# A change to a kernel

A Trainium2 kernel in raw Bass. Each change is traced through the code before it is run; then its result is given, and at the end why.

## The inputs

From the reference program:

~~~python
D_MODEL = 1024
BATCH = 1
SEQ = 256
DEPTH = 2
N_META = 16
BLOCK = 128
PAD = BLOCK - N_META
ROPE_THETA = 10000.0
NORM_EPS = 1e-6
MASK_VALUE = -1e30
MLA_HEADS = 8
MLA_Q_LORA = 256
MLA_KV_LORA = 128
MLA_NOPE = 64
MLA_ROPE = 32
MLA_V = 64
MLA_QK = MLA_NOPE + MLA_ROPE
SB_HEADS = 8
SB_HEAD_DIM = 64
DIFF_HEADS = 4
DIFF_HEAD_DIM = 64
DIFF_V_DIM = 2 * DIFF_HEAD_DIM
N_BRANCHES = 3
MLA_OUT = MLA_HEADS * MLA_V
SB_OUT = SB_HEADS * SB_HEAD_DIM
DIFF_QK = DIFF_HEADS * 2 * DIFF_HEAD_DIM
DIFF_OUT = DIFF_HEADS * DIFF_V_DIM
BRANCH_WIDTH = MLA_OUT + SB_OUT + DIFF_OUT
D_FF = 4 * D_MODEL
IN_SIZES = (MLA_Q_LORA, MLA_KV_LORA, MLA_ROPE,
            SB_OUT, SB_OUT, SB_OUT,
            DIFF_QK, DIFF_QK, DIFF_OUT,
            N_BRANCHES * D_MODEL)
IN_COLS = sum(IN_SIZES)
GRID_W = 64
CTX_LEN = 256
N_MIXERS = 4
MIX_RET, MIX_NAT, MIX_POOL, MIX_SWA = 0, 1, 2, 3
N_RET = len(range(MIX_RET, DEPTH, N_MIXERS))
N_NAT = len(range(MIX_NAT, DEPTH, N_MIXERS))
def setup_inputs(seed=0):
    out = dict(first_inputs(seed))
    for name, value in second_inputs(seed + 1).items():
        if name != "x":
            out[name + "_2"] = value
    return out
def setup_inputs(seed=0):
    import zlib
    import numpy as np
    out = dict(_drawn_inputs(seed))
    spreads = {}
    factors = {'ln1_g': 2.728,
     'mla_cq_norm_g': 8.0,
     'mla_ckv_norm_g': 8.0,
     'mla_q_norm_g': 8.0,
     'mla_k_norm_g': 8.0,
     'diff_q_norm_g': 5.307,
     'diff_k_norm_g': 5.942,
     'diff_lambda': 3.595,
     'diff_out_norm_g': 5.27,
     'gate_b': 8.0,
     'b_mod_2': 8.0,
     'norm_g_2': 8.0,
     'ret_gn_g_2': 8.0,
     'nat_rpb_2': 64.0,
     'final_norm_g_2': 8.575}
    for name, (base, spread) in spreads.items():
        noise = np.random.default_rng([zlib.crc32(name.encode()), seed]).standard_normal(out[name].shape)
        drawn = base * np.exp(spread * noise) if base else spread * noise
        out[name] = jnp.asarray(drawn.astype(out[name].dtype))
    for name, factor in factors.items():
        out[name] = (out[name] * factor).astype(out[name].dtype)
    return out
~~~

## The kernel

This version passes the check below. Parts that the changes do not touch are left out, as marked.

~~~python
from contextlib import ExitStack, contextmanager
import math
import numpy as np
import concourse.bass as bass
from concourse import mybir
F32 = mybir.dt.float32
F32R = mybir.dt.float32r
ACT = mybir.ActivationFunctionType
ALU = mybir.AluOpType
AX = mybir.AxisListType.X
P = 128
D = 1024
NC = D // P
NX, NM, NCTX = 256, 16, 256
T1 = NX + NM
# ... lines 16 to 19 left out
MH, MQK, MNOPE, MROPE, MV = 8, 96, 64, 32, 64
# ... lines 21 to 34 left out
C_SBM = C_MSK + 432
C_MC = C_SBM + 384 + T1
C_MS = C_MC + T1
C_DC = C_MS + T1
C_DS = C_DC + T1
C_RS = C_DS + T1
# ... lines 41 to 45 left out
PL = 52
# ... lines 47 to 61 left out
QUERIES, KROPE, UNITS = 12, 16, 25
# ... lines 63 to 73 left out
    at = (0,) + cuts + (n,)
# ... lines 75 to 98 left out
class Lane:
# ... lines 100 to 102 left out
        self.seen = {}
    def count(self, sem):
        return self.seen.setdefault(sem.name, Count())
    def take(self, sem, n=1, lag=0):
        c = self.count(sem)
        c.add(n)
        if c.reg is not None or c.static > lag:
            self.eng.wait_ge(sem, c.value(lag))
    def settle(self, sem):
        c = self.count(sem)
        if c.reg is not None or c.static:
            self.eng.wait_ge(sem, c.value())
# ... lines 115 to 127 left out
def build_program(nc, t):
    ctx = ExitStack()
    with ctx:
# ... lines 131 to 137 left out
        def sem(name):
            return ctx.enter_context(nc.semaphore(name))
# ... lines 140 to 151 left out
        con = sb("con", C_N)
# ... lines 153 to 162 left out
        def ar(name, at, floats, dt=F32):
            assert at + floats <= AW, (name, at + floats)
            return nc.alloc_sbuf_tensor_at(name, [P, floats], dt, offset=arena0 + 4 * at)
        qm, km = ar("qm", 0, 8 * T1), ar("km", 8 * T1, 8 * T1)
        o = 16 * T1
        sbq, sbk, dfq, dfk = (ar(n, o + 4 * T1 * i, 4 * T1) for i, n in enumerate(("sbq", "sbk", "dfq", "dfk")))
        o += 16 * T1
        vm, vs, vd = (ar(n, o + 1536 * i, 1536) for i, n in enumerate(("vm", "vs", "vd")))
        o += 3 * 1536
        outs1 = o
        ohi, olo = ar("ohi", o, 12 * T1, F32R), ar("olo", o + 12 * T1, 12 * T1, F32R)
        o += 24 * T1
        wuq, wukv = ar("wuq", outs1, 2 * 768), ar("wukv", outs1 + 1536, 1024)
        cqkv = ar("cqkv", outs1 + 2560, 3 * T1)
        krope = ar("krope", outs1 + 2560 + 3 * T1, T1)
        dout, dsq = ar("dout", 16 * T1, 4 * T1), ar("dsq", 20 * T1, 4 * T1)
        att = ar("att", o, 2624)
        stick_z0, stick_z1 = ar("stick_z0", outs1 + 8 * T1, 4 * T1), ar("stick_z1", outs1 + 20 * T1, 4 * T1)
        stick_z = ((stick_z0, 0), (stick_z1, 0), (att, 1952), (stick_z0, 432))
        stick_l = (0, 1296)
        ua = outs1 + 2560 + 4 * T1
        ua += -ua % 512
        uhi, ulo = ar("uhi", ua, NC * T1, F32R), ar("ulo", ua + NC * T1, NC * T1, F32R)
        assert max(ua, 2 * FF1 * T1) == ua and ua + 2 * NC * T1 <= AW - 2 * D
        cb = ar("cb", AW - 2 * D, 2 * D)
        assert o + 2624 <= AW - 2 * D
        gates = ar("gates", 0, 16 * T1)
        gates_h = nc.alloc_sbuf_tensor_at("gates_h", [P, N_GATES_H * T1], F32, offset=xhi_at + 4 * NC * XP)
        gates_l = nc.alloc_sbuf_tensor_at("gates_l", [P, (8 - N_GATES_H) * T1], F32, offset=xhi_at + 4 * (NC * T2 + NC * XP))
        assert NC * XP + N_GATES_H * T1 <= NC * T2
        mrg = ar("mrg", 20 * T1, 4 * T1)
        mhi, mlo = ar("mhi", 26 * T1, 8 * T1, F32R), ar("mlo", 34 * T1, 8 * T1, F32R)
        assert 42 * T1 <= outs1
        hidden1 = ar("hidden1", 0, 2 * FF1 * T1, F32R)
        fhi, flo = hidden1[:, 0:FF1 * T1], hidden1[:, FF1 * T1:2 * FF1 * T1]
        hidden2 = ar("hidden2", 0, 2 * FF2 * T2, F32R)
        ghi, glo = hidden2[:, 0:FF2 * T2], hidden2[:, FF2 * T2:2 * FF2 * T2]
        qk2 = ar("qk2", 0, RH * 4 * T2)
        v2 = ar("v2", 8192, 4 * RH * RV)
        rtab = ar("rtab", 16384, R_N)
        dec = ar("dec", 19072, 4 * 256)
        prb = ar("prb", 20096, 6 * 256)
        gated = ar("gated", 20096 + 6 * 256, 512)
        rlo = ar("rlo", 0, 16 * T2, F32R)
        rhi = ar("rhi", 8192, 16 * T2, F32R)
        qn, kn = ar("qn", 0, 8 * NX), ar("kn", 2048, 8 * T2)
        vn = ar("vn", 6144, 4 * D)
        nouts = ar("nouts", 10240, 16 * NX, F32R)
        nhi, nlo = nouts[:, 0:8 * NX], nouts[:, 8 * NX:16 * NX]
        bia = ar("bia", 14336, 4 * 384 + 256)
        nsc = ar("nsc", 19072, 6 * 512)
        npt = ar("npt", 19072 + 6 * 512, 2 * 512)
        def projection_bank(i):
            return i if i < N_EARLY else 6 + i % 2
        def score_bank(g):
            return 6 if g in (1, NH - 1) else 4
        def gate_at(i):
            return (gates, i * T1) if i < 16 else (gates_h, (i - 16) * T1) if i < 16 + N_GATES_H else (gates_l, (i - 16 - N_GATES_H) * T1)
        ps = ctx.enter_context(nc.psum_tensor("ps", [P, 8 * 512], F32))
        def bank(b, lo=0, hi=512, p0=0, p1=P):
            return ps[p0:p1, b * 512 + lo:b * 512 + hi]
        landed = [sem(f"panel_landed{i}") for i in range(RAW)]
        mod_landed = [sem(f"mod_panel_landed{i}") for i in range(2)]
        bias_in = [sem(f"bias_landed{i}") for i in range(4)]
        bank_free = [sem(f"bank_evacuated{i}") for i in range(BANKS)]
        meta_front = sem("meta_tokens_in_front")
        par_in, more_in = sem("parameters_landed"), sem("x_second_half_landed")
        const_in, tables_in, small_in, up_in, ctx_in, rtab_in, out_in, bias_made = (
            sem(n) for n in ("constants_landed", "tables_landed", "x_landed", "mla_up_weights_landed", "context_landed", "retention_tables_landed", "output_stored", "bias_by_column_stored"))
        hi_split, lo_split, panel_done, tile_done, cond_in = (
            sem(n) for n in ("weights_hi_split", "weights_lo_split", "panel_products_done", "tile_inside_panel_done", "condition_landed"))
        eps_set, silu_c, mod2_ready, mod_step = (sem(n) for n in ("eps_set", "silu_c_ready", "gains_and_gates_ready", "modulation_steps"))
        acc_ready, sc_used, gate_ready = sem("squares_accumulated"), sem("attention_scores_masked"), sem("gates_ready")
        diag_ready, rs_spread = sem("inverse_rms_on_diagonals"), sem("inverse_rms_on_all_partitions")
        sq_ready, first_half_added, stat_done, root_done, rs_ready, nx_ready, nhi_ready, nlo_ready = (
            sem(n) for n in ("squares_ready", "first_half_of_last_residual_added", "square_sums_done", "roots_done", "inverse_rms_ready", "normed_ready", "normed_hi_ready", "normed_lo_ready"))
        part_d, part_hi, part_lo = (sem(n) for n in ("hidden_ready", "hidden_hi_ready", "hidden_lo_ready"))
# ... lines 240 to 247 stand in the diff
            sem("stick_" + n) for n in ("scores_copied", "log", "softplus", "suffix_sums", "exponent", "weights"))
        lam_prod, lam_ps, lam_e, do_sq, do_ps, do_rs, do_inv, do_b, do_out = (
            sem("diff_" + n) for n in ("lambda_products", "lambda_sums", "lambda_exps", "out_squares", "out_square_sums", "out_roots", "out_inverse_roots", "out_roots_broadcast", "out_normed"))
        dk_e, rope_ready, r_arg, r_e, r_s, r_p, r_o, r_vc, r_acc, r_sq, r_var, r_rs, r_gn = (
            sem("retention_" + n) for n in ("decay_exp", "rope", "decay_exponents", "decays", "scores", "decayed_scores", "out", "values_centred", "squares_added", "squares", "square_sums", "roots", "normed"))
        n_qk, n_s, n_mx, n_e, n_p, n_t, n_pt, n_o, n_hi, n_lo = (
            sem("neighbour_" + n) for n in ("projections_copied", "scores", "biased_and_row_maxima", "exps", "probs", "transposed", "transposed_copied", "out", "out_hi", "out_lo"))
        wide_free, bias_win = sem("wide_tiles_evacuated"), sem("bias_windowed")
        fin_ready = sem("output_chunk_ready")
        block = ctx.enter_context(nc.Block())
        n_panels = t["panels"].shape[0]
        def width1(layer):
            return NX if layer == DEPTH - 1 else T1
        def wait_tiles(lane):
            for b in range(BANKS):
                k = (lane.tile.static - b + BANKS - 1) // BANKS
                if k > 0:
                    lane.eng.wait_ge(bank_free[b], k)
        def wait_tile(lane, n):
            lane.eng.wait_ge(bank_free[n % BANKS], n // BANKS + 1)
        def stick_bufs(hh):
            (zt, z), l = stick_z[hh % 4], stick_l[hh % 2]
            return tuple((v[:, c:c + 416], v[0:16, c + 416:c + 432]) for v, c in ((zt, z), (att, l)))
        def sums_apart(m):
            return m < NC - 1
        def residual_tiles_of(K):
            return [(K * (m + 1) // 8 - K * m // 8, K * (m + 1) % 8 != 0) for m in range(NC)]
        @block.sync
        def _(sp):
            sp.dma_start(par[:, :], t["par"]).then_inc(par_in, 16)
            x_in = h[:, :].rearrange("p (c n) -> p c n", c=NC)[:, :, 0:T1]
            sp.dma_start(x_in[:, 0:NC // 2], t["x"][:, 0:NC // 2]).then_inc(small_in, 16)
            sp.dma_start(raw[:, 0:PW], t["panels"][0, :, :]).then_inc(landed[0], 16)
            sp.dma_start(x_in[:, NC // 2:NC], t["x"][:, NC // 2:NC]).then_inc(more_in, 16)
            for s in range(1, AHEAD):
                sp.dma_start(raw[:, s * PW:(s + 1) * PW], t["panels"][s, :, :]).then_inc(landed[s], 16)
            sp.dma_start(con[:, 0:C_ROW], t["con"][:, 0:C_ROW]).then_inc(const_in, 16)
            for s in range(AHEAD, RAW):
                sp.dma_start(raw[:, s * PW:(s + 1) * PW], t["panels"][s, :, :]).then_inc(landed[s], 16)
            sp.dma_start(con[:, C_ROW:C_N], t["con"][:, C_ROW:C_N]).then_inc(tables_in, 16)
            sp.dma_start(cb[:, :], t["cond"].broadcast_to([P, 2 * D])).then_inc(cond_in, 16)
            trips = n_panels // RAW - 1
            with sp.Fori(0, trips) as i:
                for s in range(RAW):
                    sp.wait_ge(panel_done, i * RAW + (s + 1))
                    sp.dma_start(raw[:, s * PW:(s + 1) * PW],
                                 t["panels"][bass.ds(i * RAW + (RAW + s), 1), :, :].rearrange("a p n -> p (a n)")).then_inc(landed[s], 16)
            for s in range(n_panels % RAW):
                sp.wait_ge(panel_done, trips * RAW + s + 1)
                sp.dma_start(raw[:, s * PW:(s + 1) * PW], t["panels"][(trips + 1) * RAW + s, :, :]).then_inc(landed[s], 16)
            for m in range(NC):
                sp.wait_ge(fin_ready, m + 1)
                sp.dma_start(t["out"][:, m, :], h[:, m * T2:m * T2 + NX]).then_inc(out_in, 16)
            sp.wait_ge(out_in, 16 * NC)
        @block.gpsimd
        def _(pool):
            pool.memset(eps[:, :], EPS).then_inc(eps_set, 1)
            pool.memset(steady[:, :], 1.0).then_inc(eps_set, 1)
            def meta_ahead(layer):
                pool.wait_ge(nlo_ready, (3 * layer + 2) * NC)
                for x in (xhi, xlo):
# ... lines 309 to 319 stand in the diff
            n_halves = 2 * DEPTH * MODT
            pool.wait_ge(tables_in, 16)
            def modulation(k):
                s = k % 2
                if k >= 2:
                    pool.wait_ge(mod_step, 2 * (k - 1) + (k - 2) // 4)
                pool.dma_start(modraw[:, s * MOD_W:(s + 1) * MOD_W], t["mod"][k, :, :]).then_inc(mod_landed[s], 16)
                hh = (k - n_halves) // 8 + NH + 2
                if 0 <= hh < NH and k % 8 == 7:
                    pool.dma_start(t["skew"][hh, :, :, :],
                                   t["rpb"][hh, :, :].unsqueeze(1).broadcast_to([15, GW, 127])).then_inc(bias_made, 16)
# ... lines 331 to 336 stand in the diff
            pool.wait_ge(bias_made, 16 * NH)
            pool.wait_ge(rs_ready, 2 * DEPTH + 5)
            pool.wait_ge(rtab_in, 32)
            def windowed(c):
                at = c % 2 * 768
                pool.wait_ge(bias_in[c % 2 * 2], 32 * (c // 2 + 1))
                pool.wait_ge(bias_in[c % 2 * 2 + 1], 32 * (c // 2 + 1))
                bb = bia[:, at:at + 768].rearrange("p (r j) -> p r j", r=12)
                pool.tensor_tensor(bb, bb, rtab[:, R_WIN:R_WIN + GW].unsqueeze(1).broadcast_to([P, 12, GW]), ALU.add).then_inc(bias_win, 1)
            for hh in range(NH):
                if hh >= 4 and hh % 2 == 0:
                    pool.wait_ge(n_mx, 4 * (hh // 2 - 1))
                for b in range(2):
                    src = t["skew"]
                    skewed = bass.AP(tensor=src.tensor, offset=((hh * 15 + 5 - b) * GW) * 127 + 63,
                                     ap=[[126, GW], [GW * 127, 6], [1, GW]])
                    pool.dma_start(bia[b * GW:(b + 1) * GW, (hh % 4) * 384:(hh % 4) * 384 + 384].rearrange("p (r j) -> p r j", r=6),
                                   skewed).then_inc(bias_in[hh % 4], 16)
                if hh == 3:
                    pool.wait_ge(nlo_ready, (3 * DEPTH + 5) * NC)
                    windowed(0)
                    for k in range(n_halves - MOD_LATE + 2, n_halves):
                        modulation(k)
                if hh >= 3 and hh % 2:
                    windowed(hh // 2)
        @block.tensor
        def _(pe):
            lane = Lane(pe)
            ones, ident = con[:, C_ONES:C_ONES + P], con[:, C_ID:C_ID + P]
            def three(out, w_hi, w_lo, x_hi, x_lo, start, stop):
                pe.matmul(out, w_hi, x_hi, start=start, stop=False)
                pe.matmul(out, w_hi, x_lo, start=False, stop=False)
                return pe.matmul(out, w_lo, x_hi, start=False, stop=stop)
            def both(x_hi, x_lo):
                return bass.AP(tensor=x_hi.tensor, offset=x_hi.offset, ap=[list(x_hi.ap[0]), [x_lo.offset - x_hi.offset, 2], [1, NX]])
            def apart(b, w_hi, w_lo, x_hi, x_lo, start, stop):
                if stop:
                    pe.matmul(bank(b, NX, 2 * NX), w_lo, x_hi, start=False, stop=False)
                last = pe.matmul(bank(b), w_hi, both(x_hi, x_lo), start=start, stop=stop)
                if not stop:
                    last = pe.matmul(bank(b, NX, 2 * NX), w_lo, x_hi, start=False, stop=False)
                return last
            def panel():
                s = lane.panel.slot(RAW)
                lane.panel.add()
                pe.wait_ge(lo_split, lane.panel.value())
                return (lambda u, n=P: whi[:, s * PW + u * P:s * PW + u * P + n],
                        lambda u, n=P: wlo[:, s * PW + u * P:s * PW + u * P + n])
            def new_bank():
                b, r = lane.tile.slot(BANKS), lane.tile.round(BANKS)
                if not isinstance(r, int) or r > 0:
                    pe.wait_ge(bank_free[b], r)
                lane.tile.add()
                return b
            def first_tiles(T, w, count=FIRST, middle=None, x=(xhi, xlo)):
                banks = [new_bank() for _ in range(count)]
                pans = [panel() for _ in range(count)]
                def walk(k, js):
                    xh, xl = (v[:, k * w:k * w + T] for v in x)
                    if 0 in js:
                        lane.take(nhi_ready)
                    two_sums = T == NX
                    for j in js:
                        wh, wl = pans[j]
                        if not two_sums or k == 0:
                            pe.matmul(bank(banks[j], 0, T), wh(k), xh, start=(k == 0), stop=False)
                        low = bank(banks[j], NX, 2 * NX) if two_sums else bank(banks[j], 0, T)
                        pe.matmul(low, wl(k), xh, start=False, stop=False)
# ... lines 405 to 492 left out
            def stats_last(T):
                sums_last(T)
                stay_busy(4, 7, 0)
                for i, c0 in enumerate(NORM_TILES[T]):
# ... lines 497 to 502 left out
            def fold_spread(T, diags=rs):
                for i, c0 in enumerate(NORM_TILES[T]):
# ... lines 505 to 552 left out
            def up(x):
                lane.take(low_out)
                lane.take(up_in, 32)
                wv = wukv[:, :].rearrange("p (h d) -> p h d", h=MH)[:, :, MNOPE:P]
                for i in range(2 * MH + 3):
                    b = new_bank()
                    if i < MH:
                        for k in range(2):
                            last = pe.matmul(bank(b, 0, T1, 0, MQK), wuq[:, k * 768 + i * MQK:k * 768 + (i + 1) * MQK],
                                             cqkv[:, k * T1:(k + 1) * T1], start=(k == 0), stop=(k == 1))
                    elif i < 2 * MH:
                        hh = i - MH
                        last = pe.matmul(bank(b, 0, T1, 0, MNOPE), wukv[:, hh * P:hh * P + MNOPE], cqkv[:, 2 * T1:3 * T1], start=True, stop=True)
                    else:
                        c0, n = QT[i - 2 * MH]
# ... lines 568 to 571 left out
            def units():
# ... lines 573 to 580 left out
                us = ([(dfq, i, 0, P) for i in range(4)] + [(qm, i, 0, MQK) for i in range(MH)] + [(dfk, i, 0, P) for i in range(4)] + [(krope, 0, MNOPE, MQK)]
                      + [(km, i, 0, MNOPE) for i in range(MH)])
# ... lines 583 to 585 left out
                for u, (tens, i, p0, p1) in enumerate(us):
                    lane.take(u_sq)
                    if u < QUERIES:
                        for t, (c0, n) in enumerate(QT):
                            z, at = (C_ROW2 + 31, Q_AT + query_roots_at(2 * i, True)[t]) if p1 == P else (C_ONES, Q_AT + query_roots_at(i, False)[t])
                            last = pe.matmul(bank(7, at, at + 2, 0, n), sq[0:p1, (u % 3) * T1 + c0:(u % 3) * T1 + c0 + n], con[0:p1, z:z + 2], start=True, stop=True)
                    elif u != KROPE:
                        n = u - QUERIES - (u > KROPE)
                        lane.take(u_rs, lag=2)
                        if n == 1:
                            lane.take(q_rs)
                        for r0, r1 in ((0, 64), (64, P)) if p1 == P else ((0, MQK),):
                            last = pe.matmul(bank(6 + n % 2, 0, T1, r0, r1), con[r0:r1, C_ONES:C_ONES + r1 - r0], sq[r0:r1, (u % 3) * T1:(u % 3 + 1) * T1], start=True, stop=True)
                    lane.take(u_x)
                    if p1 != MNOPE:
                        perm = (C_P128 if p1 == P else C_P96) + p0
                        lane.take(u_rot, lag=2)
                        last = pe.matmul(bank(4 + u % 2, 0, T1, p0, p1), con[p0:p1, perm:perm + p1 - p0], tens[p0:p1, i * T1:(i + 1) * T1], start=True, stop=True)
                    last.then_inc(u_ps, 1)
                    if u in UNIT_FILL[1:]:
                        filler(UNIT_FILL.index(u))
                lane.settle(u_rot)
                return filler
            def scores(b, q, k, w0, p0, rows):
                def s(c0, n, k0, kn_, out0):
                    return pe.matmul(bank(b, out0, out0 + kn_, 0, n), q[p0:p0 + rows, w0 + c0:w0 + c0 + n], k[p0:p0 + rows, w0 + k0:w0 + k0 + kn_], start=True, stop=True)
# ... lines 612 to 615 left out
            def score_pair(w0):
                for c0, n, k0, kn_, out0 in ((0, 128, 0, 128, 0), (0, 128, 256, 16, 128), (128, 128, 0, 272, 144), (256, 16, 256, 16, 416)):
                    for a in range(2):
                        p0 = 64 * a
                        last = pe.matmul(bank(4 + a, out0, out0 + kn_, 0, n), dfq[p0:p0 + 64, w0 + c0:w0 + c0 + n], dfk[p0:p0 + 64, w0 + k0:w0 + k0 + kn_], start=True, stop=True)
# ... lines 621 to 631 left out
            def values(b, v, v0, dv, p0, pt, out0=0):
                def out(lo, hi):
                    return bank(b, out0 + lo, out0 + hi, p0, p0 + dv)
# ... lines 635 to 639 left out
            for layer in range(DEPTH):
# ... lines 641 to 662 left out
                lane.take(u_out, 6)
                scores(4, qm, km, 0, 0, MQK)
                scores(5, qm, km, T1, 0, MQK)
                for n in range(len(UNIT_FILL), 16):
                    filler(n)
                lane.take(u_out, 6)
                def stick_scores(hh):
                    p0, w0 = 64 * (hh % 2), hh // 2 * T1
                    if hh:
                        lane.take(z_ready)
                    for c0, n, out0 in ((0, 128, 0), (128, 128, 272), (256, 16, 416)):
                        last = pe.matmul(bank(4, out0, out0 + T1 - c0, 0, n), sbk[p0:p0 + 64, w0 + c0:w0 + c0 + n], sbq[p0:p0 + 64, w0 + c0:w0 + T1], start=True, stop=True)
# ... lines 675 to 682 left out
                for hh in range(MH):
# ... lines 684 to 690 left out
                    if hh + 2 < MH:
                        scores(4 + hh % 2, qm, km, (hh + 2) * T1, 0, MQK)
                    elif hh == MH - 1:
# ... lines 694 to 697 left out
                latent_values(MH // 2 - 1)
                stick_scores(1)
                lane.count(sc_used).add(MH)
# ... lines 701 to 706 left out
                for hh in range(SH):
# ... lines 708 to 725 left out
                    if hh % 2:
                        lane.take(stick_ready, 2)
                        b, pair = new_bank(), (stick_bufs(hh - 1)[0], z)
                        for i in range(3):
                            for j in range(2):
                                p0, v0, w_ = 64 * j, (hh - 1 + j) * 64, pair[j]
                                if i == 0:
                                    last = pe.matmul(bank(b, 0, 272, p0, p0 + 64), vs[:, v0:v0 + 64], w_[0][:, 0:272], start=True, stop=False)
                                elif i == 1:
                                    last = pe.matmul(bank(b, 128, 272, p0, p0 + 64), vs[:, 512 + v0:512 + v0 + 64], w_[0][:, 272:416], start=False, stop=False)
                                else:
                                    last = pe.matmul(bank(b, 256, 272, p0, p0 + 64), vs[0:16, 1024 + v0:1024 + v0 + 64], w_[1], start=False, stop=True)
# ... lines 738 to 781 left out
            def block2():
# ... lines 783 to 789 left out
                def ret_scores(r):
                    for i, (kt, q0) in enumerate(((0, 0), (1, 0), (2, 0), (3, 0), (2, NX), (3, NX))):
# ... lines 792 to 848 left out
                def nat_scores(g):
# ... lines 850 to 855 left out
                    for j in range(2):
                        p0 = 64 * j
                        pe.matmul(bank(score_bank(g) + j), qn[p0:p0 + 64, c * NX + tt * P:c * NX + (tt + 1) * P], kn[p0:p0 + 64, c * T2:(c + 1) * T2], start=True, stop=True).then_inc(n_s, 1)
# ... lines 859 to 897 left out
        def _(act):
# ... lines 899 to 926 left out
            def col(tens, i, w, n):
                return tens[:, i * w:i * w + n] if isinstance(i, int) else tens[:, bass.ds(i * w, n)]
            def evacuated():
                act.wait_ge(bank_free[lane.tile.slot(BANKS)], lane.tile.round(BANKS) + 1)
            def squares(m, T):
# ... lines 932 to 961 left out
            def residual(K, T, norm_=None, gain=None, fold=False, dst=xhi):
                norm_ = T if norm_ is None else norm_
                for m, (ends, inside) in enumerate(residual_tiles_of(K)):
# ... lines 965 to 977 left out
                    elif norm_:
# ... lines 979 to 981 left out
                        squares(m, norm_)
# ... lines 983 to 995 left out
            for m in range(NC):
                squares(m, T1)
# ... lines 998 to 1006 left out
            for layer in range(DEPTH):
# ... lines 1008 to 1024 left out
                for i in range(2 * MH + 3):
                    lane.take(up_done)
                    b = lane.tile.slot(BANKS)
                    if i % 2 == 0:
                        if i < MH:
                            act.activation(qm[0:MQK, i * T1:(i + 1) * T1], bank(b, 0, T1, 0, MQK), ACT.Copy).then_inc(bank_free[b], 1)
                        elif i < 2 * MH:
                            j = i - MH
                            act.activation(km[0:MNOPE, j * T1:(j + 1) * T1], bank(b, 0, T1, 0, MNOPE), ACT.Copy).then_inc(bank_free[b], 1)
                        else:
                            j = i - 2 * MH
# ... lines 1036 to 1046 left out
                def filler(n):
# ... lines 1048 to 1058 left out
                    else:
                        for j, (c0, m) in enumerate(QT):
# ... lines 1061 to 1064 left out
                made = ([first + 4 + i for i in range(4)] + [first + 8 + up_tile(i) for i in range(MH)] + [first + 8 + up_tile(f) + 1 for f in UP_FILL] + [first + 3]
                        + [first + 8 + up_tile(i) for i in range(MH, 2 * MH)])
                L = layer * PL
                src = ([(dfq, i, 0, P, L + P_DQ) for i in range(4)] + [(qm, i, 0, MQK, L + P_MQ) for i in range(MH)] + [(dfk, i, 0, P, L + P_DK) for i in range(4)]
                       + [(krope, 0, MNOPE, MQK, L + P_MK)] + [(km, i, 0, MNOPE, L + P_MK) for i in range(MH)])
                def key_root(v):
                    n = v - QUERIES - (v > KROPE)
                    rows, width = (P, 64) if v < KROPE else (MQK, MQK)
                    if n == 1:
                        wait_tile(lane, made[KROPE - 1])
                    lane.take(u_out, lag=2)
                    act.activation((rs, modprod)[n % 2][0:rows, 0:T1], bank(6 + n % 2, 0, T1, 0, rows), ACT.Sqrt, bias=eps[0:rows, 0:1], scale=1.0 / width).then_inc(u_rs, 1)
                def query_roots():
                    for c0, n, rows, c in ((0, 16, P, C_RS + 1), (16, 8, 16, C_RS + 1), (24, 32, P, C_RS), (56, 16, 16, C_RS)):
                        last = act.activation(sm[0:rows, QR + c0:QR + c0 + n], bank(7, Q_AT + c0, Q_AT + c0 + n, 0, rows), ACT.Sqrt, bias=con[0:rows, c:c + 1])
                    last.then_inc(q_rs, 1)
                def squares_of(u):
                    tens, i, p0, p1, g = src[u]
                    c0 = (u % 3) * T1
                    if u in (KROPE + 1, KROPE + 2):
                        act.activation(sq[MNOPE:MQK, c0:c0 + T1], sq[MNOPE:MQK, (KROPE % 3) * T1:(KROPE % 3 + 1) * T1], ACT.Copy)
                    wait_tile(lane, made[u])
                    act.activation(sq[p0:p1, c0:c0 + T1], tens[p0:p1, i * T1:(i + 1) * T1], ACT.Square).then_inc(u_sq, 1)
# ... lines 1088 to 1091 left out
                for u in range(UNITS + 2):
                    if u < UNITS:
                        lane.take(u_sq)
                    if u >= 2:
                        lane.take(u_ps)
                        if u - 2 == QUERIES - 1:
                            query_roots()
                        elif u - 2 >= QUERIES and u - 2 != KROPE:
                            key_root(u - 2)
                    if u + 1 < UNITS:
                        squares_of(u + 1)
                    if u < UNITS:
                        tens, i, p0, p1, g = src[u]
                        x = tens[p0:p1, i * T1:(i + 1) * T1]
                        act.activation(x, x, ACT.Identity, scale=par[p0:p1, g:g + 1]).then_inc(u_x, 1)
# ... lines 1107 to 1116 left out
                def exps(at, a):
                    lane.take(sm_ready)
                    for i, (c0, n, rows) in enumerate(((0, 144, 128), (144, 272, 128), (416, 16, 16))):
# ... lines 1120 to 1123 left out
                def gate():
# ... lines 1125 to 1128 left out
                    tens, at = gate_at(i)
                    act.activation(tens[:, at:at + T], bank(b, 0, T), ACT.Identity, bias=par[:, g + i:g + i + 1]).then_inc(bank_free[b], 1)
# ... lines 1131 to 1143 left out
                for hh in range(MH):
                    if hh + 1 < MH:
# ... lines 1146 to 1173 left out
                pair_hi(MH // 2 - 1)
# ... lines 1175 to 1210 left out
                def sigmoids(mp):
# ... lines 1212 to 1214 left out
                    for m in (2 * mp, 2 * mp + 1):
                        tens, at = gate_at(2 * NC + m)
                        last = act.activation(tens[:, at:at + T], tens[:, at:at + T], ACT.Sigmoid)
# ... lines 1218 to 1460 left out
        def _(dve):
            lane = Lane(dve)
            def step(ins):
                ins.then_inc(dstep, 1)
                lane.take(dstep)
# ... lines 1466 to 1491 left out
            def col(tens, i, w, n):
                return tens[:, i * w:i * w + n] if isinstance(i, int) else tens[:, bass.ds(i * w, n)]
            def own(b):
                dve.wait_ge(bank_free[b], lane.tile.round(BANKS) + 1)
            def inverse_roots(T):
                for b, i0, n in NORM_PARTS[T]:
                    lane.count(stat_done).add()
                    lane.take(root_done)
                    dve.reciprocal(sm[:, 52 + i0:52 + i0 + n], sm[:, 48 + i0:48 + i0 + n]).then_inc(dstep if i0 + n < len(NORM_TILES[T]) else rs_ready, 1)
                    lane.take(dstep if i0 + n < len(NORM_TILES[T]) else rs_ready)
# ... lines 1502 to 1545 left out
            def mod_half():
                j = mod_count.slot(4)
                half, m = j % 2, j // 2
                landed, done = lane.count(mod_landed[half]), lane.count(mod_step)
# ... lines 1550 to 1553 left out
                for s in range(2):
                    w = modraw[:, half * MOD_W:(half + 1) * MOD_W]
                    if done.reg is not None or done.static > 1:
                        dve.wait_ge(mod_step, done.value(1))
# ... lines 1558 to 1561 left out
                    done.add(1)
                if j == 3:
# ... lines 1564 to 1568 left out
                    done.add(1)
# ... lines 1570 to 1573 left out
            def residual(K, T, update, norm_=None, mod=None, between=None, gain=None, dst=(xhi, xlo)):
# ... lines 1575 to 1577 left out
                for m, (ends, inside) in enumerate(residual_tiles_of(K)):
# ... lines 1579 to 1635 left out
            def softmax_masked(b, at, a, head, diff=False):
                lane.take(s_ready)
                for (c0, n, rows), q, done in zip(TILES3, query_roots_at(head, diff), (None, dstep, sc_used)):
                    masked = dve.scalar_tensor_tensor(att[0:rows, at + c0:at + c0 + n], bank(b, c0, c0 + n, 0, rows), sm[0:rows, QR + q:QR + q + 1], con[0:rows, C_MSK + c0:C_MSK + c0 + n],
                                                      ALU.mult, ALU.add)
                    if done:
                        masked.then_inc(done, 1)
                lane.take(dstep)
                for i, (c0, n, rows) in enumerate(TILES3):
# ... lines 1645 to 1651 left out
            def copy(dst, b, scale=None, p0=0, p1=P, n=T1):
                if scale is None:
                    dve.tensor_copy(dst, bank(b, 0, n, p0, p1)).then_inc(bank_free[b], 1)
                else:
                    dve.tensor_scalar(dst, bank(b, 0, n, p0, p1), scale, None, ALU.mult).then_inc(bank_free[b], 1)
# ... lines 1657 to 1671 left out
            for layer in range(DEPTH):
# ... lines 1673 to 1683 left out
                T = width1(layer)
                for i in range(NC):
                    def rooted():
                        b = lane.tile.slot(BANKS)
                        dst, p0, p1 = ((cqkv[:, i * T1:(i + 1) * T1], 0, P) if i < 3 else (krope[MNOPE:MQK, :], MNOPE, MQK) if i == 3
                                       else (dfq[:, (i - 4) * T1:(i - 3) * T1], 0, P))
                        dve.tensor_tensor(dst, bank(b, 0, T1, p0, p1), modprod[p0:p1, 0:T1], ALU.mult).then_inc(bank_free[b], 1)
                    if i:
                        next_panel(rooted)
                    else:
                        next_panel()
                        lane.take(rs_spread, len(NORM_TILES[T1]))
                        step(dve.tensor_copy(modprod[:, 0:T1], bank(5, 0, T1)))
                        rooted()
                    lane.tile.add()
                    if i in NORMED_IN_FIRST:
                        normed_x(NORMED_IN_FIRST[i])
                    if i - 1 in NORMED_IN_FIRST:
                        normed_lo(NORMED_IN_FIRST[i - 1])
                    if i == 4:
                        if layer == 0:
                            dve.wait_ge(tables_in, 16)
                        lane.take(low_rs)
                        dve.reciprocal(rs[0:2, 0:T1], rs[0:2, 0:T1]).then_inc(low_inv, 1)
                    elif i == 6:
                        lane.take(low_b)
                        for c in range(3):
                            g = L + (P_CQ + c if c < 2 else P_CKV)
                            v_ = cqkv[:, c * T1:(c + 1) * T1]
                            last = dve.scalar_tensor_tensor(v_, v_, par[:, g:g + 1], bank(6 + c // 2, 0, T1), ALU.mult, ALU.mult)
                        last.then_inc(low_out, 1)
                for i in range(2 * MH + 3):
                    lane.take(up_done)
                    b = lane.tile.slot(BANKS)
                    if i % 2:
                        if i < MH:
                            copy(qm[0:MQK, i * T1:(i + 1) * T1], b, None, 0, MQK)
                        elif i < 2 * MH:
                            copy(km[0:MNOPE, (i - MH) * T1:(i - MH + 1) * T1], b, None, 0, MNOPE)
                        else:
                            j = i - 2 * MH
                            n = QT[j][1]
                            copy(vm[0:n, j * 512:(j + 1) * 512], b, None, 0, n, 512)
                    lane.tile.add()
                    if i in UP_FILL:
                        next_panel()
                        j = UP_FILL.index(i)
                        b = lane.tile.slot(BANKS)
                        dve.tensor_tensor(dfk[:, j * T1:(j + 1) * T1], bank(b, 0, T1), modprod[:, 0:T1], ALU.mult).then_inc(bank_free[b], 1)
                        lane.tile.add()
                    if i - 4 in NORMED_IN_UP:
                        normed_lo(NORMED_IN_UP[i - 4])
                    if i in NORMED_IN_UP:
                        normed_x(NORMED_IN_UP[i])
                lane.take(nlo_ready, 2)
                lp = L + P_LAM
                lam2 = par[0:64, lp:lp + 4].rearrange("p (a b) -> p a b", b=2)
                dve.tensor_tensor(sm[0:64, 40:42], lam2[:, :, 0:1].rearrange("p a b -> p (a b)"), lam2[:, :, 1:2].rearrange("p a b -> p (a b)"), ALU.mult).then_inc(lam_prod, 1)
                def filler(n):
                    lane.panel.add()
                    split()
                    if n < 8:
                        lane.tile.add()
                    elif n % 4 == 3:
                        lane.tile.add(len(QT))
                src = ([(dfq, i, 0, P) for i in range(4)] + [(qm, i, 0, MQK) for i in range(MH)] + [(dfk, i, 0, P) for i in range(4)] + [(krope, 0, MNOPE, MQK)]
                       + [(km, i, 0, MQK) for i in range(MH)])
                def turned(u):
# ... lines 1752 to 1763 stand in the diff
                    x = tens[0:p1, i * T1:(i + 1) * T1]
                    root = (rs, modprod)[(v - QUERIES - (v > KROPE)) % 2][0:p1, 0:T1]
                    lane.take(u_rs)
                    step(dve.reciprocal(root, root))
                    dve.tensor_tensor(x, x, root, ALU.mult).then_inc(u_out, 1)
                for u in range(UNITS + 2):
                    if u < UNITS:
                        lane.take(u_ps)
                        if u <= KROPE:
                            turned(u)
                    if u == KROPE:
                        dve.tensor_copy(km[MNOPE:MQK, :].rearrange("p (h n) -> p h n", h=MH), krope[MNOPE:MQK, :].unsqueeze(1).broadcast_to([MROPE, MH, T1])).then_inc(kr_ready, 1)
                        lane.take(kr_ready)
                    if u - 2 == QUERIES - 1:
                        lane.take(q_rs)
                        dve.reciprocal(sm[:, QR:QR + 16], sm[:, QR:QR + 16])
                        dve.reciprocal(sm[0:16, QR + 16:QR + 24], sm[0:16, QR + 16:QR + 24])
                        dve.reciprocal(sm[:, QR + 24:QR + 56], sm[:, QR + 24:QR + 56])
                        dve.reciprocal(sm[0:16, QR + 56:QR + 72], sm[0:16, QR + 56:QR + 72]).then_inc(q_inv, 1)
                        lane.take(q_inv)
                    elif u - 2 >= QUERIES and u - 2 != KROPE:
                        normed(u - 2)
                    if u - UNIT_LAG in UNIT_FILL:
                        filler(UNIT_FILL.index(u - UNIT_LAG))
                step(dve.memset(sm[:, 12:24], 1.0))
                def pair_lo(c):
                    b = lane.tile.slot(BANKS)
                    lane.take(ohi_ready)
                    dve.tensor_tensor(olo[:, c * T1:(c + 1) * T1], bank(b, 0, T1), ohi[:, c * T1:(c + 1) * T1].bitcast(F32), ALU.subtract).then_inc(bank_free[b], 1)
                    lane.tile.add()
                def stick_pair_lo(c):
                    b = lane.tile.slot(BANKS)
                    lane.take(ohi_ready)
                    if T == T1:
                        at = c * T1 + NX
                        dve.tensor_tensor(olo[:, at:at + NM], bank(b, 0, NM), ohi[:, at:at + NM].bitcast(F32), ALU.subtract)
                    at = c * T1
                    dve.tensor_tensor(olo[:, at:at + NX], bank(b, NM, T1), ohi[:, at:at + NX].bitcast(F32), ALU.subtract).then_inc(bank_free[b], 1)
                    lane.tile.add()
                def latent_probs(hh):
                    a = hh % 3
                    softmax_scales(a)
                    for i, (c0, n, rows) in enumerate(TILES3):
                        v = att[0:rows, a * 432 + c0:a * 432 + c0 + n]
                        last = dve.tensor_scalar(v, v, sm[0:rows, 24 + 3 * a + i:25 + 3 * a + i], None, ALU.mult)
                    last.then_inc(p_ready, 1)
                def latent_lo(c):
                    lane.tile.add(2)
                    pair_lo(c)
                softmax_masked(4, 0, 0, 0)
                softmax_masked(5, 432, 1, 1)
                filler(14)
                latent_probs(0)
                filler(15)
                for hh in range(MH):
                    if 0 < hh < MH - 1:
                        softmax_masked(4 + (hh + 1) % 2, (hh + 1) % 3 * 432, (hh + 1) % 3, hh + 1)
                    if hh >= 3 and hh % 2:
                        latent_lo(hh // 2 - 1)
                    if hh + 1 < MH:
                        latent_probs(hh + 1)
                    lane.take(pt_ready)
                    if hh and hh % 2 == 0:
                        lane.take(o_ready)
                    pt = PT + (hh % 2) * 656
                    dve.tensor_copy(att[0:16, pt + 384:pt + 656], bank(7, 0, 272, 0, 16)).then_inc(ptm_ready, 1)
                    if hh:
# ... lines 1831 to 1850 left out
                latent_lo(MH // 2 - 1)
# ... lines 1852 to 1875 left out
                for hh in range(DH):
# ... lines 1877 to 1882 left out
                    for i, (c0, n, rows) in enumerate(TILES3):
# ... lines 1884 to 1886 left out
                    for i, (c0, n, rows) in enumerate(TILES3):
# ... lines 1888 to 1907 left out
                def branch(mp, br):
                    def products():
                        for j in range(2):
                            tens, at = gate_at(br * NC + 2 * mp + j)
                            b, gate = lane.tile.slot(BANKS, j), tens[:, at:at + T]
# ... lines 1913 to 1919 left out
                    next_panel(products)
                    lane.tile.add(2)
                    wait_tiles(lane)
                    if br:
                        for j in range(2):
                            tens, at = gate_at(br * NC + 2 * mp + j)
                            dst = mrg[:, (mp % 2 * 2 + j) * T1:(mp % 2 * 2 + j) * T1 + T]
                            ins = dve.tensor_tensor(dst, dst, tens[:, at:at + T], ALU.add)
# ... lines 1928 to 2054 left out
            def block2():
# ... lines 2056 to 2074 left out
                def rope(hd):
# ... lines 2076 to 2080 left out
                    dve.tensor_tensor(t1, x2, si, ALU.mult).then_inc(dstep, 1)
                    dve.tensor_tensor(t2_, x1, si, ALU.mult).then_inc(dstep, 1)
                    lane.take(dstep, 2)
                    dve.tensor_tensor(x1, x1, co, ALU.mult).then_inc(dstep, 1)
                    dve.tensor_tensor(x2, x2, co, ALU.mult).then_inc(dstep, 1)
                    lane.take(dstep, 2)
# ... lines 2087 to 2267 left out
def constants():
    con = np.zeros((P, C_N), np.float32)
# ... lines 2270 to 2273 left out
    con[0, C_RS2], con[1, C_RS2] = 1.0 / 256, 1.0 / P
    con[:, C_RS], con[:, C_RS + 1] = EPS * MQK, EPS * 64
    p96 = np.zeros((P, P))
    for i in range(MROPE // 2):
        a, b = MNOPE + i, MNOPE + MROPE // 2 + i
# ... lines 2279 to 2299 left out
    for d, cc, cs_, rows in ((MROPE, C_MC, C_MS, [MNOPE]), (64, C_DC, C_DS, [0, 64])):
# ... lines 2301 to 2303 left out
        con[:, cc:cc + T1] = 1.0
        for r in rows:
            con[r:r + d, cc:cc + T1] = np.concatenate([c, c])
# ... lines 2307 to 2330 left out
def all_panels(a):
    out = []
    for l in range(DEPTH):
# ... lines 2334 to 2337 left out
        rope[:, MNOPE:MNOPE + MROPE] = kr
# ... lines 2339 to 2358 left out
def parameters(a):
    par = np.zeros((P, P_N), np.float32)
    for l in range(DEPTH):
# ... lines 2362 to 2366 left out
        par[:MQK, o + P_MQ] = a["mla_q_norm_g"][l]
        par[:MQK, o + P_MK] = a["mla_k_norm_g"][l]
# ... lines 2369 to 2383 left out
    con, rt = constants()
# ... lines 2385 to 2408 left out
~~~

## The check

Each version is built for the chip and then run in the instruction-level simulator with its race detector on. The run must end, and the outputs must be finite and agree with the reference within bounds. A version can fail by a data race, a semaphore race, a deadlock, NaN or inf, wrong values, a read of memory that it has not written, or a refusal by the build. The simulator fills memory that was never written with NaN and refuses most reads of bytes that still belong to an earlier tile. The race detector takes semaphore waits and drains, with what follows from them, as order. Queue order serves between TensorE's matmuls and transposes, except in the row-tile case below; on another engine it does not order a compute instruction's write after an earlier compute instruction's read, whatever the distance. It also counts as data races, when nothing orders them, two engines on one PSUM bank and 32-partition quadrant, reads included; two matmuls from different row tiles of one tiling mode into one bank and quadrant; and two Pool instructions in which different Q7 cores both read or both write the same 16 partitions, the cores being counted from each operand's start partition. A wait on an engine's compute instruction covers its earlier compute instructions. Most reads of SBUF or PSUM bytes last written under another tensor's name are refused, padding included.

## Change 1, to the kernel above

~~~diff
--- before.py
+++ after.py
@@ -240,8 +240,8 @@
         dstep, astep = sem("dve_step"), sem("act_step")
         low_sq, low_ps, low_rs, low_inv, low_b, low_out, up_done, kr_ready = (
             sem("low_rank_" + n) for n in ("squares", "square_sums", "roots", "inverse_roots", "roots_broadcast", "normed", "up_products", "rope_key_copied"))
-        u_sq, u_x, u_ps, u_rot, u_rs, q_rs, q_inv, u_out = (
-            sem("head_norm_" + n) for n in ("squares", "gained", "products", "rotation_read", "key_roots", "query_roots", "query_inverse_roots", "done"))
+        u_sq, u_x, u_ps, u_rot, u_cos, u_rs, q_rs, q_inv, u_out = (
+            sem("head_norm_" + n) for n in ("squares", "gained", "products", "rotation_read", "times_cosine", "key_roots", "query_roots", "query_inverse_roots", "done"))
         s_ready, sm_ready, e_ready, p_ready, pt_ready, ptc_ready, ptm_ready, o_ready, ohi_ready, olo_ready = (
             sem("attention_" + n) for n in ("scores", "row_maxima", "exps", "probs", "transposed", "transposed_copied", "meta_transposed_copied", "out", "out_hi", "out_lo"))
         z_ready, ln_ready, soft_ready, cum_ready, arg_ready, stick_ready = (
@@ -309,11 +309,18 @@
                     v = x[:, 0:NC * XP].rearrange("p (c n) -> p c n", c=NC)
                     last = pool.tensor_copy(v[:, :, 0:NM], v[:, :, T1:XP].bitcast(F32))
                 last.then_inc(meta_front, 1)
+            def times_cosine(layer):
+                us = [(dfq, i, 0, P) for i in range(4)] + [(qm, i, 0, MQK) for i in range(MH)] + [(dfk, i, 0, P) for i in range(4)]
+                for u, (tens, i, p0, p1) in enumerate(us):
+                    pool.wait_ge(u_ps, layer * UNITS + u + 1)
+                    x, cc = tens[p0:p1, i * T1:(i + 1) * T1], C_DC if p1 == P else C_MC
+                    pool.tensor_tensor(x, x, con[p0:p1, cc:cc + T1], ALU.mult).then_inc(u_cos, 1)
             def merged_lo(layer, m):
                 T, at = width1(layer), (m % 4) * T1
                 pool.wait_ge(part_hi, layer * (NC + FF1) + m + 1)
                 pool.tensor_tensor(mlo[:, m * T1:m * T1 + T], mrg[:, at:at + T], mhi[:, m * T1:m * T1 + T].bitcast(F32), ALU.subtract).then_inc(part_lo, 1)
             meta_ahead(0)
+            times_cosine(0)
             for m in range(NC):
                 merged_lo(0, m)
             first_layer_halves = 16
@@ -331,6 +338,7 @@
             for k in range(n_halves - MOD_LATE + 2):
                 if k == first_layer_halves + 2:
                     meta_ahead(1)
+                    times_cosine(1)
                     for m in range(NC):
                         merged_lo(1, m)
                 modulation(k)
@@ -1752,12 +1760,13 @@
                     tens, i, p0, p1 = src[u]
                     a = u % 2
                     x = tens[p0:p1, i * T1:(i + 1) * T1]
-                    cc, ss = (C_DC, C_DS) if p1 == P else (C_MC, C_MS)
+                    ss = C_DS if p1 == P else C_MS
                     rot = tmp[p0:p1, a * T2:a * T2 + T1]
                     dve.tensor_tensor(rot, bank(4 + a, 0, T1, p0, p1), con[p0:p1, ss:ss + T1], ALU.mult).then_inc(u_rot, 1)
-                    dve.tensor_tensor(x, x, con[p0:p1, cc:cc + T1], ALU.mult).then_inc(dstep, 1)
+                    if u == KROPE:
+                        dve.tensor_tensor(x, x, con[p0:p1, C_MC:C_MC + T1], ALU.mult).then_inc(dstep, 1)
                     lane.take(u_rot)
-                    lane.take(dstep)
+                    lane.take(dstep if u == KROPE else u_cos)
                     step(dve.tensor_tensor(x, x, rot, ALU.add))
                 def normed(v):
                     tens, i, p0, p1 = src[v]
~~~

### Trace

1. Hunks in order.
 - Semaphore list: adds `u_cos` ("head_norm_times_cosine") between `u_rot` and `u_rs`, with the name string at the same place.
 - Pool: new `times_cosine(layer)`, 16 in-place multiplies of `dfq` (4), `qm` (8, rows 0 to 95) and `dfk` (4) by `con` columns `C_DC` or `C_MC`. Each waits on `u_ps` and increments `u_cos`. It is called after `meta_ahead(0)`.
 - Pool: `times_cosine(1)` is called after `meta_ahead(1)`, at k = 18.
 - DVE `turned(u)`: the cosine multiply stays only for `u == KROPE`; otherwise the wait on `dstep` becomes a wait on `u_cos`.

2. Semaphore tuple. Nine targets (`u_sq, u_x, u_ps, u_rot, u_cos, u_rs, q_rs, q_inv, u_out`) meet nine strings. The printed semaphore groups come to well under half of the 256 that the Trainium skill gives per core, even with a handful for `RAW` and `BANKS`. Nothing is short.

3. Unit numbering. The Pool list is 4 + 8 + 4 = 16 entries, u = 0..15, in the order of the PE's `us` and the DVE's `src`. `KROPE` is 16 and `UNITS` is 25 = 4+8+4+1+8. The PE issues one `last.then_inc(u_ps, 1)` per unit, 25 per layer. Layer 0: u = 0 waits 1, u = 7 waits 8, u = 15 waits 16. Layer 1: u = 0 waits 26, u = 15 waits 41. These are exactly the counts reached when that unit's increment arrives.

4. Question: may Pool overwrite x while the rotation matmul or ScalarE still uses it? For u < 16, p1 is 128 or 96, so `if p1 != MNOPE` holds and `last` is the rotation matmul that reads `tens[p0:p1, ...]`. The increment is attached to that matmul, which the Trainium skill's PSUM page names as a completion signal. Before it the PE does `lane.take(u_sq)` and `lane.take(u_x)`, so ScalarE's Square read and its in-place gain `act.activation(x, x, ACT.Identity, ...)` are complete too. The wait on `u_ps` therefore orders every earlier reader and writer of this x before Pool's access.

5. Question: does the DVE add read x before Pool has finished? `lane.take(dstep if u == KROPE else u_cos)` stands immediately before `step(dve.tensor_tensor(x, x, rot, ALU.add))`. At u = 0 of layer 0 the wait is for 1, at u = 15 for 16; in layer 1 it is 17 to 32. `turned` runs only under `if u <= KROPE`, so takes and increments match at 16 a layer. The layer loop is Python, so these counts are static. Every Q7 core works through the Pool stream in order, so instruction u+1 cannot complete ahead of u, and the n-th count stands for the n-th multiply.

6. `dstep` accounting. For u < 16 the multiply that incremented `dstep` is gone and so is its take; at u = 16 both remain. The final `step` increments and takes one as before. The removed wait ordered only the removed write. `rot` in `tmp` is still guarded by `lane.take(u_rot)`, and reuse of slot a two units later follows the `step` on the add that read it. At u = 16, p0 = 64 and both operands of the kept multiply are rows 64 to 95, so they still start in one quadrant.

7. Question: are the cosine tables in SBUF when Pool first reads them? `times_cosine(0)` precedes Pool's own `pool.wait_ge(tables_in, 16)`. Which side of `C_ROW` the cosine columns fall on is left out, so the later DMA has to be assumed. DVE executes `dve.wait_ge(tables_in, 16)` at i == 4 of layer 0, then at i == 6 `last.then_inc(low_out, 1)`. The PE's `up` begins with `lane.take(low_out)`, and its `units` matmuls follow, so `u_ps` carries the order to Pool. The first part of `con` is loaded under `const_in`; the PE multiplies by `con` ones and permutations to produce the same counts. The exact const wait is left out.

8. Operands. All three are F32 SBUF tensors starting at partition 0, with 128 or 96 rows and T1 = 272 columns; no PSUM is touched, as GpSimd requires. `constants()` fills all rows of `con[:, cc:cc + T1]` with 1.0 and overwrites the rotated rows. `qm` rows 0 to 95 are written as `qm` by ScalarE (even heads) or DVE (odd heads); `dfq` and `dfk` by DVE under their own names. No byte is read under another name.

9. Pool neighbours. With every operand starting at partition 0, core k serves the same 16 partitions in every new instruction, so no pair of cores shares a group. Within one layer each multiply has its own x, so there is no Pool write over an earlier Pool read among them. `meta_ahead` touches `xhi`/`xlo`. `merged_lo` writes `mlo` at 34*T1 to 42*T1, whereas `dfk` ends at 32*T1; it also reads `mhi` from 26*T1, which overlays `dfq`/`dfk`. Those bytes are rewritten by ScalarE after attention, and the attention products descend from the DVE adds that waited on `u_cos`, so the Pool access comes earlier. `gates` over `qm` stands on the same chain.

10. Deadlock, layer 0. Pool waits `nlo_ready` >= 16 in `meta_ahead(0)`, then `u_ps`. DVE blocks in `turned(0)` until Pool answers, so 16 must be reachable before the units finish. DVE does `normed_lo` in the first-tile and up loops and `lane.take(nlo_ready, 2)` ahead of the unit loop; this fits 8 raw splits plus 8 normed ones. The definitions are left out, but the normed x must exist for the fillers that project inside the unit loop. The PE at u + 2 waits for `u_rot` of u, which DVE issues before it waits for Pool, and `u_ps` of u needs nothing from `u_cos` of u. No cycle closes.

11. Deadlock, layer 1. At k = 18 Pool has issued modulations 0 to 17; the last, k = 17, waits `mod_step` >= 32 + 3 = 35, as before. Modulation 18 already came after all of `merged_lo(1, m)`, whose `part_hi` comes after attention, so putting the cosines between delays no DMA behind a new dependency. Pool reaches the point on the same condition as its meta copy.

12. Later readers. `normed(v)` for `dfk` runs on DVE after the add's `step`. PE scores take `u_out`, a later DVE increment, so they follow both the add and Pool's product. ScalarE does not return to x of a query or `dfk` unit in the printed unit loop.

13. Weighing. The arithmetic is the same fp32 product, with only the engine changed. The riskiest new access is Pool's in-place write to x beside the PE rotation read; `last.then_inc(u_ps, 1)` on that very matmul closes it, and `lane.take(... u_cos)` closes the return. What remains uncertain is the unseen count behind `nlo_ready`. The forecast is that the version passes.

Verdict before the run: it passes the check (chance of passing: 90 in 100).

### Result

The version passed the check. It also gave the right result on a Trainium2 chip.

## Why change 1 passed

A near version failed with a data race:

~~~text
RaceCondition: Serialization hazard (Pool instruction with Q7 core 4 reading SBUF partitions 64-79 then Pool instruction with Q7 core 0 reading SBUF partitions 64-79): the earlier instruction is Pool instruction #25 and engine Pool is only synchronized with Pool instructions through #24 when the current instruction issues; two Q7 cores both reading, or both writing, the same 16 SBUF partitions at the same time can corrupt data and hang the Pool engine (seen on trn2 hardware). Make the Pool engine wait for the earlier instruction's completion before it issues the current one.
Earlier instruction:
[cut]
~~~

From that version to this one:

~~~diff
--- before.py
+++ after.py
@@ -311,5 +311,5 @@
                 last.then_inc(meta_front, 1)
             def times_cosine(layer):
-                us = [(dfq, i, 0, P) for i in range(4)] + [(qm, i, 0, MQK) for i in range(MH)] + [(dfk, i, 0, P) for i in range(4)] + [(krope, 0, MNOPE, MQK)]
+                us = [(dfq, i, 0, P) for i in range(4)] + [(qm, i, 0, MQK) for i in range(MH)] + [(dfk, i, 0, P) for i in range(4)]
                 for u, (tens, i, p0, p1) in enumerate(us):
                     pool.wait_ge(u_ps, layer * UNITS + u + 1)
@@ -1764,6 +1764,8 @@
                     rot = tmp[p0:p1, a * T2:a * T2 + T1]
                     dve.tensor_tensor(rot, bank(4 + a, 0, T1, p0, p1), con[p0:p1, ss:ss + T1], ALU.mult).then_inc(u_rot, 1)
+                    if u == KROPE:
+                        dve.tensor_tensor(x, x, con[p0:p1, C_MC:C_MC + T1], ALU.mult).then_inc(dstep, 1)
                     lane.take(u_rot)
-                    lane.take(u_cos)
+                    lane.take(dstep if u == KROPE else u_cos)
                     step(dve.tensor_tensor(x, x, rot, ALU.add))
                 def normed(v):
~~~

The easiest place to break is the end of `us` in `times_cosine`. All 16 listed units, `dfq`, `qm` and `dfk`, start at partition 0, so each Q7 core keeps the same 16 partitions from one multiply to the next. The next unit, `krope`, occupies rows `MNOPE` to `MQK`, partitions 64 to 95. Counted from that start, core 0 takes 64-79, which core 4 serves in a multiply starting at 0.

The near version kept `(krope, 0, MNOPE, MQK)` in `us`, and its message names that overlap: core 4, then core 0, both reading 64-79. The later instruction is the `krope` multiply, the only printed Pool compute instruction that starts at partition 64, and the earlier one is likely the last `dfk` multiply. The Pool wait on `u_ps` did not order them. For unit 16 the PE's `lane.take(u_rot, lag=2)` covers the rotation of unit 14, which the DVE issues before it takes `u_cos` for that unit. That chain reaches Pool's multiply of unit 13. A second one reaches unit 14: the `u_x` that the PE takes for unit 16 follows ScalarE's `key_root(14)`, whose `lane.take(u_out, lag=2)` waits for the DVE's `normed(12)`, and that comes after `turned(14)`. No printed chain reaches Pool's multiply of unit 15, the last one on `dfk`.

This version ends `us` at `dfk` and gives `krope` to the DVE under `if u == KROPE:`. The rule is the message's; the GPSIMD page also says that consecutive Pool instructions are no barrier between cores. For the 16 units left, `u_ps` orders earlier users of x before Pool, and `u_cos` orders Pool before the DVE add.

The trace in hindsight. The forecast was right. Step 9 decided it: "With every operand starting at partition 0, core k serves the same 16 partitions". Steps 4 and 5 close the cross-engine hazards. Step 13 ranked the PE rotation read as riskiest, while the near run failed at the Pool core map.

Step 2 is false in "well under half of the 256": the printed semaphores outside `landed` and `bank_free` number 112, against a half of 128, before `RAW` and `BANKS` are added. There is still room.

Steps 7 and 10 rested partly on left-out lines, the const wait and the `nlo_ready` increments. The pass settles both doubts for the simulated run. The separate chip run gave the right result.

To carry over. When elementwise work moves to Pool, compare the start partitions of successive Pool instructions. If they differ and share partitions, check that the wait before the later one really follows from the earlier one's completion.
